# A change to a kernel

A Trainium2 kernel in raw Bass. Each change is traced through the code before it is run; then its result is given, and at the end why.

## The inputs

From the reference program:

~~~python
D_MODEL = 1024
BATCH = 1
SEQ = 512
DEPTH = 2
CHUNK = 64
Q_BLOCK = 128
N_MIXERS = 2
DIFF_HEADS = 8
DIFF_HEAD_DIM = D_MODEL // (2 * DIFF_HEADS)
SB_HEADS = 16
SB_HEAD_DIM = D_MODEL // SB_HEADS
N_GROUPS = 4
EXPERTS_PER_GROUP = 8
N_EXPERTS = N_GROUPS * EXPERTS_PER_GROUP
TOP_K = 2
EXPERT_HIDDEN = D_MODEL // 2
MOE_BLOCK = 128
RMS_EPS = 1e-6
SUBLN_EPS = 1e-5
MEM_LEN = 256
EPS = 1e-6
GLA_HEADS = 4
GLA_DV = 96
GLA_DK = 48
GLA_QK = GLA_HEADS * GLA_DK
GLA_WIDTH = GLA_HEADS * GLA_DV
GLA_GATE_RANK = 16
GLA_TAU = 16.0
GLA_CHUNK = 64
CONV_WIDTH = 256
CONV_K = 3
MLA_HEADS = 6
MLA_NOPE = 64
MLA_ROPE = 32
MLA_V = 64
MLA_Q_RANK = 256
MLA_KV_RANK = 256
MLA_WIDTH = MLA_HEADS * MLA_V
ROPE_BASE = 10000.0
D_MIX = GLA_WIDTH + CONV_WIDTH + MLA_WIDTH
MEM_HEADS = 4
MEM_HEAD_DIM = 128
MEM_INNER = MEM_HEADS * MEM_HEAD_DIM
IN_WIDTH = sum(IN_SPLITS)
_drawn_inputs = setup_inputs
def setup_inputs(seed=0):
    out = dict(first_inputs(seed))
    for name, value in second_inputs(seed + 1).items():
        if name != "x":
            out[name + "_2"] = value
    return out
def setup_inputs(seed=0):
    import zlib
    import numpy as np
    out = dict(_drawn_inputs(seed))
    spreads = {}
    factors = {'norm1_g': 3.373,
     'diff_lambda_k1': 8.0,
     'diff_lambda_q2': 8.0,
     'diff_subln_g': 3.934,
     'router_group_b': 5.185,
     'router_expert_b': 3.932,
     'gla_b_gate_2': 8.0,
     'gla_norm_2': 5.772,
     'mla_q_norm_2': 8.0,
     'mla_kv_norm_2': 8.0,
     'norm_xattn_2': 8.0,
     'norm_mem_2': 8.0,
     'norm_final_2': 2.826}
    for name, (base, spread) in spreads.items():
        noise = np.random.default_rng([zlib.crc32(name.encode()), seed]).standard_normal(out[name].shape)
        drawn = base * np.exp(spread * noise) if base else spread * noise
        out[name] = __import__('jax').numpy.asarray(drawn.astype(out[name].dtype))
    for name, factor in factors.items():
        out[name] = (out[name] * factor).astype(out[name].dtype)
    return out
~~~

## The kernel

This version passes the check below. Parts that the changes do not touch are left out, as marked.

~~~python
import math
from contextlib import ExitStack
import numpy as np
import concourse.bass as bass
from concourse import mybir
F32 = mybir.dt.float32
F32R = mybir.dt.float32r
I32 = mybir.dt.int32
ALU = mybir.AluOpType
ACT = mybir.ActivationFunctionType
AX = mybir.AxisListType.X
P = 128
D = 1024
S = 512
T = S // P
KD = D // P
DEPTH = 2
BANK = 512
BANKS = 8
SLOTS = 4
SLOT = 4096
# ... lines 22 to 24 left out
DIFF_LAMBDA_INIT = 0.8 - 0.6 * math.exp(0.0)
SB_HEADS = 16
HD = 64
# ... lines 28 to 38 left out
MEM = 256
MT = MEM // P
GH, GDK, GDV, CHUNK = 4, 48, 96, 64
GQK, GV = GH * GDK, GH * GDV
# ... lines 43 to 91 left out
        self.kind, self.arg, self.fill, self.load, self.turn, self.residual = kind, arg, fill, load, turn, residual
# ... lines 93 to 109 left out
    for what, s in attention_steps(DIFF_HEADS, AHEAD, ()):
# ... lines 111 to 114 left out
def diff_fills():
    numbered = [what_s for what_s in diff_order() if what_s[0] != "mod_rest"]
    return {what_s: n for n, what_s in enumerate(numbered)}
def gla_fill(stage, what, h, part=0):
    first = stage.fill + 16
# ... lines 120 to 129 left out
AHEAD = 2
MOD_CHUNKS = 4
# ... lines 132 to 139 stand in the diff
        kinds += [("mod", layer), ("norm", ("first1", layer)), ("qkv", layer),
                  ("diff" if layer == 0 else "stick", layer)]
# ... lines 142 to 146 left out
    for layer in range(DEPTH):
# ... lines 148 to 165 left out
    plan, last_reader, fill, seen, residual, updates, scaled, grouped, tiles = [], [], 0, {}, None, 0, 0, 0, 0
    for kind, arg in kinds:
# ... lines 168 to 181 left out
        if kind in ("attn_out", "mix_out", "x_out"):
            residual = ("fills", fill)
        if kind in ("combine", "final"):
# ... lines 185 to 188 left out
def build_program(nc, x, c, norm1_g, norm2_g, ada_w, ada_b, diff_w_in, diff_w_out,
# ... lines 190 to 196 left out
    TABLE_WIDTH = tables.shape[1]
    plan, last_reader = plan_stages()
    ctx = ExitStack()
    with ctx:
        def sbuf(name, shape, dtype=F32):
            return ctx.enter_context(nc.sbuf_tensor(name, shape, dtype))
        def semaphore(name):
            return ctx.enter_context(nc.semaphore(name))
# ... lines 205 to 209 left out
        HT, HT_R = twofold("normed_by_feature", [P, KD, S])
        BIGA, BIGA_R = twofold("projections", [P, T * 3136])
        RING, RING_R = twofold("weight_ring", [P, SLOTS, SLOT])
        X = sbuf("residual", [P, T, D])
        GB = sbuf("gates", [P, 2, D])
        SCR, SCR_R = twofold("scratch", [P, 6144])
        CON = sbuf("constants", [P, TABLE_WIDTH])
        COLS = sbuf("columns", [P, 4, KD])
        GCOL = sbuf("gain_columns", [P, 10, KD])
# ... lines 219 to 227 left out
        ones = const("ones")
# ... lines 229 to 233 left out
        LAMV = sbuf("lambda_vectors", [P, 4, HD])
        LAM = sbuf("lambda", [P, 8])
        SUBG = sbuf("subln_gain", [P, 2])
        MODC = sbuf("modulation_columns", [P, 4, KD])
        CCOL = sbuf("condition", [P, 4, KD])
# ... lines 239 to 246 left out
        ROPES = sbuf("rope_tables", [P, 5, T, ROPE // 2])
        COS, SIN, ANGLE = ROPES[:, 0], ROPES[:, 1], ROPES[:, 2:5]
        CB = ROPES.rearrange("p a t n -> p (a t n)")[:, 0:KD * 32].rearrange("p (k n) -> p k n", k=KD)
        POSI = sbuf("positions", [P, T], I32)
# ... lines 251 to 258 left out
        mod_d = nc.dram_tensor("modulation", [DEPTH, 6 * D], F32, kind="Internal").ap()
# ... lines 260 to 262 left out
        slot_loaded = [semaphore(f"slot_loaded{n}") for n in range(SLOTS)]
# ... lines 264 to 267 left out
        def full_wait(eng, n):
            eng.wait_ge(bank_full[n % BANKS], n // BANKS + 1)
        def drained_wait(eng, n):
            eng.wait_ge(bank_drained[n % BANKS], n // BANKS + 1)
        def free_wait(eng, n):
            if n >= BANKS:
                eng.wait_ge(bank_drained[n % BANKS], n // BANKS)
        def loaded_wait(eng, u):
            eng.wait_ge(slot_loaded[u % SLOTS], 16 * (u // SLOTS + 1))
        def bank(n):
            return PS[:, n % BANKS, :]
        def slot(u, width, k=KD):
            return RING[:, u % SLOTS, 0:k * width].rearrange("p (k n) -> p k n", k=k)
        def residual_wait(eng, stage, t=None):
# ... lines 282 to 293 left out
        dve_prepared = semaphore("dve_prepared")
        sumsq_ready = semaphore("sumsq_ready")
        rstd_ready = semaphore("rstd_ready")
        xn_ready = semaphore("xn_ready")
# ... lines 298 to 307 stand in the diff
        group_normed = semaphore("group_normed")
        negmax_ready = semaphore("negmax_ready")
# ... lines 310 to 349 left out
        late_inputs_in = semaphore("late_inputs_in")
# ... lines 351 to 378 left out
        YB = BIGA[:, 1536:2048]
        GE = BIGA[:, 2048:2304]
        GR = BIGA[:, 2304:2560]
        Y2 = BIGA[:, 0:8192].rearrange("p (j t n) -> p j t n", j=2, t=T)
        PART = SLOT // 2
        PART_AT = [RING[:, n // 2, PART * (n % 2):PART * (n % 2 + 1)] for n in range(2 * SLOTS)]
        PART_AT += [buf.rearrange("p a n -> p (a n)")[:, PART * n:PART * (n + 1)] for buf in (HT, XN) for n in range(2)]
# ... lines 386 to 393 stand in the diff
        VM = SCR[:, 4608:6144].rearrange("p (t h n) -> p t h n", t=T, h=MH)
        XQT = BIGA[:, 0:2048].rearrange("p (h s) -> p h s", h=XH)
        XKT = BIGA[:, 2048:3072].rearrange("p (h s) -> p h s", h=XH)
        XV = BIGA[:, 3072:4096].rearrange("p (t n) -> p t n", t=MT)
        def SA(s):
            return SCR[:, 1024 * (s % 3):1024 * (s % 3 + 1)].rearrange("p (m n) -> p m n", m=2)
# ... lines 400 to 427 left out
        def gate_piece(n):
# ... lines 429 to 431 left out
            first = (GV if j == 1 else 0) + half * width
# ... lines 433 to 463 left out
        def gains(stage):
            which, layer = stage.arg
# ... lines 466 to 469 left out
            if which == "mem":
                return MEMT, MT, GCOL[:, 8 + layer, :], None
            return X, T, GCOL[:, {"mix": 4, "xattn": 6}[which] + layer, :], None
        def lane_columns(stage, k):
            if stage.arg[0] == "first2":
                h, j = divmod(k, KD // 2)
                return slice(BANK * h + j, BANK * (h + 1), KD // 2)
# ... lines 477 to 482 stand in the diff
            b = 3 * (g % 2)
            return PS[:, b:b + 3, :].rearrange("p b n -> p (b n)")
# ... lines 485 to 487 left out
        E_BUF = [SCR[:, n * STICK_W:(n + 1) * STICK_W] for n in range(2)]
        A_BUF = [SCR[:, (2 + n) * STICK_W:(3 + n) * STICK_W] for n in range(2)]
# ... lines 490 to 495 left out
        def by_row(w, n0, n1):
            return w[:, n0:n1].rearrange("(p k) n -> p k n", p=P)
# ... lines 498 to 500 left out
            loads = whole_loads(stage)
            return [load for unit in loads for load in (unit, None)] if stage.units else loads
# ... lines 503 to 510 stand in the diff
            if stage.kind == "attn_out":
                w = diff_w_out[0] if layer == 0 else sb_w_out[0]
                return [(BANK, KD, by_chunk(w, n * BANK, (n + 1) * BANK)) for n in range(2)]
            if stage.kind == "project":
                return [(w, KD, by_row(w_in_2[layer], n, n + w)) for n, w in IN_CHUNKS]
            if stage.kind == "latent_up":
                return [(MH * MQ, 2, by_row(mla_w_uq_2[layer], 0, MH * MQ)),
# ... lines 518 to 529 left out
        def unit_width(stage, i):
            return IN_CHUNKS[i][1] if stage.kind == "project" else BANK
        def rounded_slot(u, width):
            return RING_R[:, (u % SLOTS) * SLOT:(u % SLOTS) * SLOT + KD * width].rearrange("p (k n) -> p k n", k=KD)
        def product_after(stage, steps=1):
            after = plan[plan.index(stage) + steps]
            return after if after.units else None
# ... lines 537 to 560 stand in the diff
                layer = stage.arg
                def modulation_columns(layer, quarters):
                    for q, part in quarters:
                        columns, row = MODC[:, q, :], mod_d[layer, part * D:(part + 1) * D]
                        if q < 2:
                            sp.dma_start(columns, row.rearrange("(p k) -> p k", p=P)).then_inc(mod_columns_in, 16)
                        else:
# ... lines 568 to 578 stand in the diff
                    modulation_columns(1, ((0, 0), (1, 1), (2, 3), (3, 4)))
                    residual_wait(sp, stage)
                    modulation_gates(1)
                if stage.kind == "attn_out":
                    if layer:
                        drained_wait(sp, plan[[p.kind for p in plan].index("route")].fill)
# ... lines 585 to 590 left out
                    sp.dma_start(RB[:, 0:GROUPS], router_group_b[layer].partition_broadcast(P)).then_inc(router_in, 16)
                    sp.dma_start(RB[:, GROUPS:], router_expert_b[layer].rearrange("g e -> (g e)").partition_broadcast(P)).then_inc(router_in, 16)
                if stage.kind == "final":
                    residual_wait(sp, stage)
                    g = final_norm_g if stage.arg == 0 else norm_final_2
                    sp.dma_start(GB[:, 0, :], g.partition_broadcast(P)).then_inc(gain_in, 16)
                    if stage.arg == 1:
                        for t in range(T):
                            sp.wait_ge(residual_written, stage.updates + t + 1)
                            sp.dma_start(out[0].rearrange("(t p) n -> p t n", p=P)[:, t, :], X[:, t, :]).then_inc(stored, 16)
                        sp.wait_ge(stored, 16 * T)
                if stage.kind == "project":
# ... lines 603 to 606 left out
                    sp.dma_start(GN[:, :], gla_norm_2[layer].partition_broadcast(P)).then_inc(mixer_in, 16)
                    sp.dma_start(CWT[:, :, :], conv_w_2[layer].partition_broadcast(P)).then_inc(mixer_in, 16)
                    sp.dma_start(RG[:, 0, :], mla_q_norm_2[layer].rearrange("(p k) -> p k", p=P)).then_inc(mixer_in, 16)
                    sp.dma_start(RG[:, 1, :], mla_kv_norm_2[layer].rearrange("(p k) -> p k", p=P)).then_inc(mixer_in, 16)
                for n, load in enumerate(weight_loads(stage)):
                    if load is None:
                        continue
# ... lines 614 to 638 stand in the diff
                    sp.dma_start(MEMT, mem_2[0].rearrange("(t p) n -> p t n", p=P)).then_inc(late_inputs_in, 16)
                if stage.kind == "experts":
# ... lines 641 to 650 left out
                    for n in range(2 * PARTS):
                        if n < 2 * SLOTS and n % 2 == 0:
                            u = next(u for u in range(stage.load - SLOTS, stage.load) if u % SLOTS == n // 2)
                            full_wait(sp, last_reader[u])
                        if n == 2 * SLOTS:
                            full_wait(sp, stage.fill - 3)
                            drained_wait(sp, stage.fill - 3)
# ... lines 658 to 662 left out
                    with sp.Fori(0, later_pairs) as b:
                        for i in range(2):
                            e = sp.value_load(CTRL[0:1, bass.ds(2 * b + (i + 3), 1)], min_val=0, max_val=EXPERTS - 1)
                            for n, src in enumerate(expert_parts(e)):
                                sp.wait_ge(s.used, 2 * PARTS * b + (PARTS * i + n + 1))
                                sp.dma_start(part_at(PARTS * i + n, 4 if n < 4 else 2), src).then_inc(s.loaded[PARTS * i + n], 16)
                    sp.wait_ge(experts_over, 3 * (layer + 1))
        @block.tensor
        def _(pe):
            def fill_done(last, n):
                last.then_inc(bank_full[n % BANKS], 1)
            pe.wait_ge(inputs_in, 16 * N_FIRST)
# ... lines 675 to 691 stand in the diff
                                pe.wait_ge(xn_ready, stage.tiles_before + t + 1)
                            last = pe.transpose(bank(n)[:, t * P:(t + 1) * P], XN[:, t, lane_columns(stage, k)], ident)
                        fill_done(last, n)
                def unit_ready(i):
                    loaded_wait(pe, u0 + 2 * i + 1)
# ... lines 697 to 701 left out
                def split_fill(n, out_ap, left, right):
                    free_wait(pe, n)
# ... lines 704 to 711 left out
                if stage.kind == "qkv":
                    for j in range(24):
                        if j % 4 == 0:
                            w_high, w_low = unit_ready(j // 4)
                        cols = slice((j % 4) * P, (j % 4 + 1) * P)
# ... lines 717 to 722 left out
                if stage.kind in ("xq", "xkv"):
                    norm_fill = f0 - KD
                    if stage.kind == "xq":
                        cols, v_tiles = S, 0
                    else:
                        cols, v_tiles = MEM, MT
                    w = slot(u0, BANK)
                    loaded_wait(pe, u0)
                    for j in range(XH):
                        n = f0 + j
                        free_wait(pe, n)
# ... lines 734 to 738 left out
                    for t in range(v_tiles):
                        n = f0 + XH + t
                        if t == 0:
                            loaded_wait(pe, u0 + 1)
                            w = slot(u0 + 1, BANK)
                        free_wait(pe, n)
                        for k in range(KD):
                            last = pe.matmul(bank(n), HT[:, k, t * P:(t + 1) * P], w[:, k, :], start=k == 0, stop=k == KD - 1)
                        fill_done(last, n)
                if stage.kind == "diff":
                    for n in range(f0 - BANKS, f0):
                        drained_wait(pe, n)
                    made = {what_s: f0 + n for what_s, n in diff_fills().items()}
                    for what, s in diff_order():
                        if what in ("mod", "mod_rest"):
# ... lines 754 to 767 stand in the diff
                        rows = slice(i * P, (i + 1) * P)
                        free_wait(pe, n)
                        if what in ("map0", "map1"):
                            m = HD * (what == "map1")
                            last = pe.matmul(bank(n)[:, 0:(i + 1) * P], QT[m:m + HD, h, rows], KT[m:m + HD, h, 0:(i + 1) * P], start=True, stop=True)
                        if what == "turned":
# ... lines 774 to 820 left out
                if stage.kind in ("otrans", "mtrans", "xtrans"):
# ... lines 822 to 828 left out
                    for c in range(XH if stage.kind == "xtrans" else KD):
                        n = f0 + c
                        free_wait(pe, n)
# ... lines 832 to 834 left out
                if stage.kind in ("attn_out", "mix_out") and stage.units:
                    units = [unit_ready(0)]
                    for t in range(T):
                        cols = slice(t * P, (t + 1) * P)
# ... lines 839 to 844 left out
                elif stage.kind in ("attn_out", "mix_out", "x_out"):
                    chunks = XH if stage.kind == "x_out" else KD
                    w = [slot(u0, D, XH)[:, :, h * BANK:(h + 1) * BANK] if stage.kind == "x_out" else slot(u0 + h, BANK) for h in range(2)]
                    for t in range(T):
                        for half in range(2):
                            n = f0 + 2 * t + half
                            free_wait(pe, n)
                            if t == 0:
                                loaded_wait(pe, u0 + (0 if stage.kind == "x_out" else half))
# ... lines 854 to 861 left out
                if stage.kind == "route":
                    free_wait(pe, f0)
# ... lines 864 to 870 left out
                    free_wait(pe, f0 + 1)
# ... lines 872 to 926 left out
                if stage.kind == "project":
                    for j, (_, width) in enumerate(IN_CHUNKS):
                        w_high, w_low = unit_ready(j)
                        for t in range(T):
                            n, cols = f0 + T * j + t, slice(t * P, (t + 1) * P)
# ... lines 932 to 955 left out
                if stage.kind in ("latent", "xattn"):
# ... lines 957 to 963 left out
                    for (what, s), n in made.items():
                        h, i = divmod(s, T)
                        free_wait(pe, n)
                        if what in ("turn_q", "turn_k"):
                            src = QM if what == "turn_q" else KM
# ... lines 969 to 990 left out
                if stage.kind == "gla":
                    f_glr, f_z, f_b, f_last, f_dec = f0, f0 + 1, f0 + 3, f0 + 5, f0 + 7
                    free_wait(pe, f_glr)
# ... lines 994 to 998 left out
                    for t in range(T):
                        n = f_z + t // 2
                        if t % 2 == 0:
                            free_wait(pe, n)
# ... lines 1003 to 1006 left out
                    for first, table in ((f_b, "gla_cum"), (f_last, "gla_last")):
                        for j in range(2):
                            free_wait(pe, first + j)
                            fill_done(pe.matmul(bank(first + j)[:, 0:2 * GQK], const(table), SOFT[:, 2 * j:2 * j + 2, :].rearrange("p t n -> p (t n)"), start=True, stop=True), first + j)
                    free_wait(pe, f_dec)
# ... lines 1012 to 1017 left out
                    for h in range(GH):
                        for src in (QD, KI):
                            free_wait(pe, f)
# ... lines 1021 to 1024 left out
                    def outputs(h, n):
                        free_wait(pe, n)
                        drained_wait(pe, gla_fill(stage, "scores", h))
                        pe.wait_ge(state_ready, GH * stage.turn + h + 1)
                        for t in range(T):
                            cols = slice(t * GDV, (t + 1) * GDV)
# ... lines 1031 to 1037 left out
                    for h in range(GH):
                        for part in range(2):
                            n = gla_fill(stage, "update", h, part)
                            free_wait(pe, n)
# ... lines 1042 to 1047 left out
                        free_wait(pe, n)
                        drained_wait(pe, f0 + 8 + 2 * h)
                        drained_wait(pe, f0 + 9 + 2 * h)
                        for t in range(T):
                            cols = slice(t * P, (t + 1) * P)
# ... lines 1053 to 1057 left out
                if stage.kind == "conv":
                    pe.wait_ge(conv_in, stage.turn + 1)
                    for t in range(T):
                        n = f0 + t // 2
                        if t % 2 == 0:
                            free_wait(pe, n)
# ... lines 1064 to 1071 left out
        def _(act):
            own = [0]
            def settle(instruction):
                own[0] += 1
                instruction.then_inc(act_done, 1)
                act.wait_ge(act_done, own[0])
            def drained(instruction, n):
                instruction.then_inc(bank_drained[n % BANKS], 1)
            def unit_high(stage, i):
                if i == stage.units:
                    return
                u, width = stage.load + 2 * i, unit_width(stage, i)
                loaded_wait(act, u)
# ... lines 1085 to 1096 stand in the diff
                    if src is not X:
                        act.wait_ge(late_inputs_in, 16 * (N_LATE + stage.arg[1] + 1))
                        full_wait(act, f0 - XH - 1)
                    for t in range(tiles):
                        if src is X:
# ... lines 1102 to 1104 left out
                if stage.kind == "norm":
                    _, tiles, gain, shift = gains(stage)
                    if stage.arg[0] == "first2":
                        for t in range(T):
                            act.wait_ge(xn_ready, stage.tiles_before + t + 1)
                            act.dma_start(xn_d[t * P:(t + 1) * P, :], XN[:, t, :]).then_inc(xn_stored, 16)
# ... lines 1111 to 1117 stand in the diff
                            full_wait(act, n)
                            bias = 0.0 if shift is None else shift[:, k:k + 1]
# ... lines 1120 to 1123 left out
                if stage.kind == "qkv":
# ... lines 1125 to 1131 left out
                    for j in range(0, 8, 2):
# ... lines 1133 to 1136 left out
                        drained(act.copy(V[:, j % T, (j // T) * BANK:(j // T + 1) * BANK], bank(n)), n)
# ... lines 1138 to 1214 left out
                if stage.kind == "experts":
# ... lines 1216 to 1218 left out
                    act.sem_inc(s.y_out, 1)
# ... lines 1220 to 1313 left out
        def _(pool):
            own = [0]
            def settle(instruction):
                own[0] += 1
                instruction.then_inc(pool_done, 1)
                pool.wait_ge(pool_done, own[0])
# ... lines 1320 to 1322 left out
            def silu_piece(stage, n):
                j, t, cols, gate, room = gate_piece(n)
# ... lines 1325 to 1336 left out
            def store_group(g):
                layer, cols = mod_group(g)
                pool.dma_start(mod_d[layer, cols].rearrange("(j n) -> j n", j=MOD_CHUNKS), MOD_ROW[g % 2][0:P:32, :]).then_inc(mod_stored[g % 2], 16)
            pool.wait_ge(inputs_in, 16 * N_FIRST)
            for stage in plan:
# ... lines 1342 to 1348 left out
                if stage.kind == "diff":
                    for g in range(1, MOD_GROUPS):
                        drained_wait(pool, stage.fill + diff_fills()["mod", g])
# ... lines 1352 to 1358 left out
                if stage.kind == "latent":
                    pool.wait_ge(mixer_in, 96 * (stage.turn + 1))
                    for n in range(PIECES):
                        silu_piece(stage, n)
                        if n == 2 * T - 1:
                            pool.sem_inc(pool_cleared, 1)
                if stage.kind == "gla":
# ... lines 1366 to 1368 left out
                    pool.memset(SCR[:, 3616:3616 + 2 * BANK], 0.0).then_inc(pool_cleared, 1)
# ... lines 1370 to 1379 left out
                if stage.kind == "experts":
# ... lines 1381 to 1399 left out
                    with pool.Fori(0, n_pairs) as b:
                        for i in range(2):
                            pool.wait_ge(s.scattered, 32 * b + (16 * i + 16))
                            pool.tensor_copy(ROWS_OUT[:, :], TABI[:, 1, bass.ds(2 * b + i, 1)]).then_inc(s.out_listed, 1)
                            pool.sem_inc(s.y_free, 1)
# ... lines 1405 to 1422 left out
        def _(dve):
            own = [0]
            def settle(instruction):
                own[0] += 1
                instruction.then_inc(dve_done, 1)
                dve.wait_ge(dve_done, own[0])
            def drained(instruction, n):
                instruction.then_inc(bank_drained[n % BANKS], 1)
            def unit_low_half(stage, i):
# ... lines 1432 to 1434 left out
                loaded_wait(dve, u + 1)
                dve.tensor_tensor(rounded_slot(u, width), slot(u, width), rounded_slot(u + 1, width).bitcast(F32), ALU.subtract).then_inc(unit_low, 1)
# ... lines 1437 to 1439 left out
            dve.wait_ge(inputs_in, 16 * N_FIRST)
# ... lines 1441 to 1444 left out
            dve.tensor_copy(CB, CCOL[:, 2, :].unsqueeze(2).to_broadcast([P, KD, 32])).then_inc(dve_prepared, 1)
            for stage in plan:
# ... lines 1447 to 1457 left out
                if stage.kind == "norm":
                    src, tiles, gain, shift = gains(stage)
                    dve.wait_ge(rstd_ready, stage.scaled + 1)
                    for t in range(tiles):
                        dve.tensor_scalar(XN[:, t, :], src[:, t, :], RSTD[:, t:t + 1], None, ALU.mult).then_inc(xn_ready, 1)
# ... lines 1463 to 1482 stand in the diff
                        src_ap, dst = bank(n)[:, 0:tiles * P], HT[:, k, 0:tiles * P]
                        if shift is None:
                            drained(dve.tensor_scalar(dst, src_ap, gain[:, k:k + 1], None, ALU.mult), n)
                        else:
                            drained(dve.tensor_scalar(dst, src_ap, gain[:, k:k + 1], shift[:, k:k + 1], ALU.mult, ALU.add), n)
# ... lines 1488 to 1490 left out
                if stage.kind == "final":
                    dve.wait_ge(rstd_ready, stage.scaled + 1)
# ... lines 1493 to 1498 stand in the diff
                    for j in range(8):
                        if j % T == 0:
# ... lines 1501 to 1504 left out
                    for j in range(1, 8, 2):
                        n = f0 + 16 + j
                        full_wait(dve, n)
                        drained(dve.tensor_copy(V[:, j % T, (j // T) * BANK:(j // T + 1) * BANK], bank(n)), n)
                if stage.kind == "diff":
# ... lines 1510 to 1512 left out
                    settle(dve.tensor_tensor(LAM[:, 4:5], LAM[:, 3:4], LAM[:, 2:3], ALU.subtract))
                    settle(dve.tensor_scalar_add(LAM[:, 5:6], LAM[:, 4:5], -DIFF_LAMBDA_INIT))
                    for r in range(steps + 1):
                        g, at_step = divmod(r - AHEAD - 2 - MOD_FROM, MOD_EVERY)
                        g += 1
# ... lines 1518 to 1527 stand in the diff
                            if r >= 3:
                                full_wait(dve, made["turned", r - 3])
                            for m in range(2):
                                n = made[f"map{m}", r]
                                full_wait(dve, n)
                                drained(dve.scalar_tensor_tensor(SA(r)[:, m, 0:L], const("alibi")[:, S - L:S], slope, bank(n)[:, 0:L], ALU.mult, ALU.add), n)
                            for m in range(2):
                                drained_wait(dve, made[f"map{m}", r])
                            dve.tensor_reduce(MX[:, r % 3, :], SA(r)[:, :, 0:L], AX, ALU.max, negate=True).then_inc(negmax_ready, 1)
                        s = r - 1
                        if s >= 0:
# ... lines 1539 to 1543 left out
                            dve.scalar_tensor_tensor(SA(s)[:, 0, 0:L], SA(s)[:, 1, 0:L], RCP[:, s % 3, 1:2], SA(s)[:, 0, 0:L], ALU.mult, ALU.add).then_inc(diff_ready, 1)
# ... lines 1545 to 1577 left out
                if stage.kind in ("otrans", "mtrans", "xtrans"):
                    for c in range(1, XH if stage.kind == "xtrans" else KD, 2):
                        n = f0 + c
                        full_wait(dve, n)
                        if stage.kind == "otrans":
                            drained(dve.tensor_scalar(HT[:, c, :], bank(n), SUBG[:, 1:2], None, ALU.mult), n)
# ... lines 1584 to 1586 left out
                            chunk_low_half(product_after(stage), c - 1)
                            chunk_low_half(product_after(stage), c)
                    if product_after(stage):
# ... lines 1590 to 1596 stand in the diff
                            cols = slice(half * BANK, (half + 1) * BANK)
                            full_wait(dve, n)
                            if stage.kind == "attn_out":
                                gated_y = SCR[:, 5120 + half * BANK:5120 + (half + 1) * BANK]
                                settle(dve.tensor_tensor(gated_y, bank(n), GB[:, 0, cols], ALU.mult))
                                drained(dve.tensor_tensor(X[:, t, cols], X[:, t, cols], gated_y, ALU.add), n)
                            else:
                                drained(dve.tensor_tensor(X[:, t, cols], X[:, t, cols], bank(n), ALU.add), n)
                if stage.kind == "route":
# ... lines 1606 to 1616 left out
                    drained(dve.tensor_tensor(logits, bank(f0)[:, 0:T * 36].rearrange("p (t n) -> p t n", t=T), RB[:, :].unsqueeze(1).to_broadcast([P, T, 36]), ALU.add), f0)
# ... lines 1618 to 1635 left out
                    dve.tensor_tensor(RT("assigned"), RT("assign1"), RT("assign2"), ALU.add).then_inc(assigned, 1)
# ... lines 1637 to 1656 left out
                    settle(dve.tensor_tensor(RT("first"), RT("upto"), RT("nblocks"), ALU.subtract))
                    settle(dve.scalar_tensor_tensor(RT("first"), RT("first"), EXPERTS - 1.0, const("iota")[:, 0:EXPERTS], ALU.add, ALU.subtract))
# ... lines 1659 to 1689 left out
                    drained(dve.scalar_tensor_tensor(RT("target"), raw, -1.0, RT("empty"), ALU.add, ALU.add), f0 + 2)
# ... lines 1691 to 1695 left out
                    dve.scalar_tensor_tensor(TABI[:, 1, :], RT("target"), 2.0, half, ALU.mult, ALU.add).then_inc(blocks_ready, 1)
                if stage.kind == "experts":
# ... lines 1698 to 1706 left out
                    dve.tensor_tensor(XGT, XGT, shifts_at, ALU.add).then_inc(s.rows_ready, 1)
# ... lines 1708 to 1908 left out
                if stage.kind == "conv":
                    for j in range(2):
                        n = f0 + j
                        full_wait(dve, n)
                        part = CU2[:, 2 * j:2 * j + 2, :]
# ... lines 1914 to 1936 left out
~~~

## The check

Each version is built for the chip and then run in the instruction-level simulator with its race detector on. The run must end, and the outputs must be finite and agree with the reference within bounds. A version can fail by a data race, a semaphore race, a deadlock, NaN or inf, wrong values, a read of memory that it has not written, or a refusal by the build. The simulator fills memory that was never written with NaN and refuses most reads of bytes that still belong to an earlier tile.

## Change 1, to the kernel above

~~~diff
--- before.py
+++ after.py
@@ -132,8 +132,8 @@
 MOD_GROUPS = DEPTH * 6 * D // (MOD_CHUNKS * BANK)
 MOD_EVERY = 6
 MOD_FROM = 4
-N_FIRST = 3
-N_LATE = 2 + 4 + 10
+N_FIRST = 4
+N_LATE = 2 + 4 + 9
 def plan_stages():
     kinds = []
     for layer in range(DEPTH):
@@ -298,10 +298,12 @@
         chunk_high = semaphore("chunk_high")
         chunk_low = semaphore("chunk_low")
         unit_low = semaphore("unit_low")
-        bias_row_in = [semaphore(f"bias_row_in{n}") for n in range(2)]
         mod_stored = [semaphore(f"mod_stored{n}") for n in range(2)]
         mod_columns_in = semaphore("mod_columns_in")
-        mod_weights_and_gates_in = semaphore("mod_weights_and_gates_in")
+        mod_gates_in = semaphore("mod_gates_in")
+        first_ada_in = [semaphore(f"first_ada_in{n}") for n in range(MOD_CHUNKS)]
+        bias_row_in = semaphore("bias_row_in")
+        mod_read = semaphore("mod_read")
         squares_ready = semaphore("squares_ready")
         group_sums = semaphore("group_sums")
         group_rstd = semaphore("group_rstd")
@@ -386,8 +388,9 @@
         xn_halves = xn_d.rearrange("s (h n) -> (s h) n", h=2)
         y_halves = y_d.rearrange("s (h n) -> (s h) n", h=2)
         MOD_ROW = [SCR[:, 4096 + BANK * n:4096 + BANK * (n + 1)] for n in range(2)]
-        BIAS_ROW = [SCR[:, 5120 + BANK * n:5120 + BANK * (n + 1)] for n in range(2)]
-        FIRST_ADA = [buf[:, n:n + SLOT].rearrange("p (k n) -> p k n", k=KD) for buf, n in ((BIGA, 0), (BIGA, SLOT), (BIGA, 2 * SLOT), (SCR, 0))]
+        MOD_BIAS = GB[0:1].rearrange("p a n -> p (a n)")
+        MOD_WIDTH = MOD_CHUNKS * BANK
+        FIRST_ADA = [buf[:, n:n + SLOT].rearrange("p (k n) -> p k n", k=2) for buf, n in ((BIGA, 0), (BIGA, SLOT), (BIGA, 2 * SLOT), (SCR, 0))]
         MEMT = BIGA[:, 4096:6144].rearrange("p (t n) -> p t n", t=MT)
         QM = SCR[:, 0:2304].rearrange("p (t h n) -> p t h n", t=T, h=MH)
         KM = SCR[:, 2304:4608].rearrange("p (t h n) -> p t h n", t=T, h=MH)
@@ -477,6 +480,9 @@
             return slice(k, D, KD)
         def mod_group(g):
             return g // 3, slice(g % 3 * MOD_CHUNKS * BANK, (g % 3 + 1) * MOD_CHUNKS * BANK)
+        def ada_rows(g, i):
+            layer, cols = mod_group(g)
+            return by_row(ada_w[layer], cols.start, cols.stop)[:, 2 * i:2 * i + 2, :]
         def group_stored(eng, g):
             eng.wait_ge(mod_stored[g % 2], 16 * (g // 2 + 1))
         def stick_view(g):
@@ -503,8 +509,7 @@
         def whole_loads(stage):
             layer = stage.arg
             if stage.kind == "diff":
-                return [(BANK, KD, by_row(ada_w[mod_group(g)[0]], n, n + BANK)) for g in range(1, MOD_GROUPS)
-                        for n in range(mod_group(g)[1].start, mod_group(g)[1].stop, BANK)]
+                return [(MOD_WIDTH, 2, ada_rows(g, i)) for g in range(1, MOD_GROUPS) for i in range(MOD_CHUNKS)]
             if stage.kind == "qkv":
                 w = diff_w_in[0] if layer == 0 else sb_w_in[0]
                 return [(BANK, KD, by_row(w, n * BANK, (n + 1) * BANK)) for n in range(6)]
@@ -537,24 +542,12 @@
         block = ctx.enter_context(nc.Block())
         @block.sync
         def _(sp):
-            def bias_rows(g):
+            def bias_row(g):
                 layer, cols = mod_group(g)
-                for j, n in enumerate(range(cols.start, cols.stop, BANK)):
-                    sp.dma_start(BIAS_ROW[g % 2][32 * j:32 * (j + 1), :], ada_b[layer, n:n + BANK].partition_broadcast(32)).then_inc(bias_row_in[g % 2], 16)
-            first = [(CCOL[:, 0, :], c[0].rearrange("(p k) -> p k", p=P)), (X[:, :, :], x[0].rearrange("(t p) n -> p t n", p=P)), (CON[:, :], tables)]
-            late = [
-                (SUBG[:, 0:1], diff_subln_g[0].rearrange("(p k) -> p k", p=P)),
-                (POSI[:, :], positions_2[0].rearrange("(t p) -> p t", p=P)),
-            ]
-            for n, v in enumerate((diff_lambda_q1, diff_lambda_k1, diff_lambda_q2, diff_lambda_k2)):
-                late.append((LAMV[:, n, :], v[0].partition_broadcast(P)))
-            for n, g in enumerate((norm1_g, norm2_g, norm_mix_2, norm_xattn_2, norm_mem_2)):
-                for layer in range(DEPTH):
-                    if n == 1:
-                        late.append((GCOL[:, 2 * n + layer, :].rearrange("p (h k) -> p h k", h=2), g[layer].rearrange("(h p k) -> p h k", h=2, p=P)))
-                    else:
-                        late.append((GCOL[:, 2 * n + layer, :], g[layer].rearrange("(p k) -> p k", p=P)))
-            assert (len(first), len(late)) == (N_FIRST, N_LATE)
+                sp.dma_start(MOD_BIAS, ada_b[layer:layer + 1, cols]).then_inc(bias_row_in, 16)
+            first = [(CCOL[:, 0, :], c[0].rearrange("(p k) -> p k", p=P)), (X[:, :, :], x[0].rearrange("(t p) n -> p t n", p=P)), (CON[:, :], tables),
+                     (GCOL[:, 0, :], norm1_g[0].rearrange("(p k) -> p k", p=P))]
+            assert len(first) == N_FIRST
             for dst, src in first:
                 sp.dma_start(dst, src).then_inc(inputs_in, 16)
             for stage in plan:
@@ -568,11 +561,11 @@
                             sp.dma_start(columns.rearrange("p (h k) -> p h k", h=2), row.rearrange("(h p k) -> p h k", h=2, p=P)).then_inc(mod_columns_in, 16)
                 def modulation_gates(layer):
                     for which, part in enumerate((2, 5)):
-                        sp.dma_start(GB[:, which, :], mod_d[layer, part * D:(part + 1) * D].partition_broadcast(P)).then_inc(mod_weights_and_gates_in, 16)
+                        sp.dma_start(GB[:, which, :], mod_d[layer, part * D:(part + 1) * D].partition_broadcast(P)).then_inc(mod_gates_in, 16)
                 if stage.kind == "mod" and layer == 0:
-                    for n in range(MOD_CHUNKS):
-                        sp.dma_start(FIRST_ADA[n], by_row(ada_w[0], n * BANK, (n + 1) * BANK)).then_inc(mod_weights_and_gates_in, 16)
-                    bias_rows(0)
+                    bias_row(0)
+                    for i in range(MOD_CHUNKS):
+                        sp.dma_start(FIRST_ADA[i], ada_rows(0, i)).then_inc(first_ada_in[i], 16)
                 if stage.kind == "mod" and layer == 1:
                     for g in range(3, MOD_GROUPS):
                         group_stored(sp, g)
@@ -614,25 +607,23 @@
                     width, k, src = load
                     u = stage.load + n
                     if u == SLOTS:
-                        with nc.allow_non_contiguous_dma(reason="a few positions"):
-                            for late_dst, late_src in late:
-                                sp.dma_start(late_dst, late_src).then_inc(late_inputs_in, 16)
                         group_stored(sp, 0)
                         modulation_columns(0, ((0, 0), (1, 1)))
-                    if stage.kind == "diff" and n % MOD_CHUNKS == 0:
-                        g = n // MOD_CHUNKS + 1
-                        if g == 2:
-                            drained_wait(sp, plan[0].fill)
-                        if g > 2:
-                            drained_wait(sp, stage.fill + diff_fills()["mod", g - 2])
-                        bias_rows(g)
-                    if u >= SLOTS:
+                    if stage.kind == "diff" and n == 0:
+                        full_wait(sp, plan[0].fill)
+                        bias_row(1)
+                    if stage.kind == "diff" and n >= MOD_CHUNKS:
+                        sp.wait_ge(mod_read, n - MOD_CHUNKS + 1)
+                        if n % MOD_CHUNKS == 0:
+                            bias_row(n // MOD_CHUNKS + 1)
+                    elif u >= SLOTS:
                         full_wait(sp, last_reader[u - SLOTS])
                     sp.dma_start(slot(u, width, k), src).then_inc(slot_loaded[u % SLOTS], 16)
                 if stage.kind == "diff":
                     for g in (1, 2):
                         group_stored(sp, g)
                     modulation_columns(0, ((2, 3), (3, 4)))
+                    sp.wait_ge(mod_read, MOD_CHUNKS * (MOD_GROUPS - 2) + 1)
                     modulation_gates(0)
                 if stage.kind == "xq":
                     sp.wait_ge(mixed, 3 * (stage.turn + 1))
@@ -675,17 +666,28 @@
             for stage in plan:
                 f0, u0, layer = stage.fill, stage.load, stage.arg
                 if stage.kind == "mod" and layer == 0:
-                    pe.wait_ge(dve_prepared, 1)
-                    free_wait(pe, f0)
-                    pe.wait_ge(mod_weights_and_gates_in, 16 * MOD_CHUNKS)
-                    for k in range(KD):
-                        for n in range(MOD_CHUNKS):
-                            last = pe.matmul(bank(f0)[32 * n:32 * (n + 1), :], CB[:, k, :], FIRST_ADA[n][:, k, :], start=k == 0, stop=k == KD - 1, skip_group_check=True)
-                    fill_done(last, f0)
+                    pass
+                def mod_bias(n, g):
+                    pe.wait_ge(bias_row_in, 16 * (g + 1))
+                    for m in range(MOD_CHUNKS):
+                        pe.matmul(bank(n)[32 * m:32 * (m + 1), :], ones[0:1, 0:32], MOD_BIAS[:, m * BANK:(m + 1) * BANK], start=True, stop=False, skip_group_check=True)
+                def mod_unit(n, i, w):
+                    for k in range(2):
+                        for m in range(MOD_CHUNKS):
+                            last = pe.matmul(bank(n)[32 * m:32 * (m + 1), :], CB[:, 2 * i + k, :], w[:, k, m * BANK:(m + 1) * BANK],
+                                             start=False, stop=i == MOD_CHUNKS - 1 and k == 1, skip_group_check=True)
+                    return last
                 if stage.kind == "norm":
                     _, tiles, _, _ = gains(stage)
                     for k in range(KD):
                         n = f0 + k
+                        if stage.arg == ("first1", 0) and k == KD - 1:
+                            pe.wait_ge(dve_prepared, 1)
+                            mod_bias(plan[0].fill, 0)
+                            for i in range(MOD_CHUNKS):
+                                pe.wait_ge(first_ada_in[i], 16)
+                                last = mod_unit(plan[0].fill, i, FIRST_ADA[i])
+                            fill_done(last, plan[0].fill)
                         free_wait(pe, n)
                         for t in range(tiles):
                             if k == 0:
@@ -754,14 +756,15 @@
                             n, u = made["mod", s], u0 + MOD_CHUNKS * (s - 1)
                             if what == "mod":
                                 free_wait(pe, n)
-                                for m in range(MOD_CHUNKS):
-                                    loaded_wait(pe, u + m)
-                            for k in range(0, KD // 2) if what == "mod" else range(KD // 2, KD):
-                                for m in range(MOD_CHUNKS):
-                                    last = pe.matmul(bank(n)[32 * m:32 * (m + 1), :], CB[:, k, :], slot(u + m, BANK)[:, k, :], start=k == 0, stop=k == KD - 1,
-                                                     skip_group_check=True)
+                                mod_bias(n, s)
+                            for i in (0, 1) if what == "mod" else (2, 3):
+                                loaded_wait(pe, u + i)
+                                last = mod_unit(n, i, slot(u + i, MOD_WIDTH, 2))
+                                if i < MOD_CHUNKS - 1:
+                                    last.then_inc(mod_read, 1)
                             if what == "mod_rest":
                                 fill_done(last, n)
+                                pe.sem_inc(mod_read, 1)
                             continue
                         n = made[what, s]
                         h, i = divmod(s, T)
@@ -1085,12 +1088,28 @@
                 if u + 1 >= SLOTS:
                     full_wait(act, last_reader[u + 1 - SLOTS])
                 act.copy(rounded_slot(u + 1, width), slot(u, width)).then_inc(slot_loaded[(u + 1) % SLOTS], 16)
+            late = [
+                (SUBG[:, 0:1], diff_subln_g[0].rearrange("(p k) -> p k", p=P)),
+                (POSI[:, :], positions_2[0].rearrange("(t p) -> p t", p=P)),
+            ]
+            for n, v in enumerate((diff_lambda_q1, diff_lambda_k1, diff_lambda_q2, diff_lambda_k2)):
+                late.append((LAMV[:, n, :], v[0].partition_broadcast(P)))
+            for n, g in enumerate((norm1_g, norm2_g, norm_mix_2, norm_xattn_2, norm_mem_2)):
+                for layer in range(DEPTH):
+                    if n == 1:
+                        late.append((GCOL[:, 2 * n + layer, :].rearrange("p (h k) -> p h k", h=2), g[layer].rearrange("(h p k) -> p h k", h=2, p=P)))
+                    elif n or layer:
+                        late.append((GCOL[:, 2 * n + layer, :], g[layer].rearrange("(p k) -> p k", p=P)))
+            assert len(late) == N_LATE
+            with nc.allow_non_contiguous_dma(reason="a few positions"):
+                for dst, src in late:
+                    act.dma_start(dst, src).then_inc(late_inputs_in, 16)
             act.wait_ge(inputs_in, 16 * N_FIRST)
             act.activation(CCOL[:, 1, :], CCOL[:, 0, :], ACT.Exp, scale=-1.0).then_inc(act_prepared, 1)
             for stage in plan:
                 f0, layer = stage.fill, stage.arg
                 if stage.kind == "qkv" and layer == 0:
-                    act.wait_ge(dve_prepared, 2)
+                    act.wait_ge(dve_prepared, 3)
                     act.activation(LAM[:, 2:4], LAM[:, 0:2], ACT.Exp).then_inc(act_prepared, 1)
                 if stage.kind in ("norm", "final"):
                     src, tiles = (X, T) if stage.kind == "final" else gains(stage)[0:2]
@@ -1111,7 +1130,7 @@
                     if product_after(stage):
                         unit_high(product_after(stage), 0)
                     if stage.arg == ("first1", 0):
-                        act.wait_ge(dve_prepared, 3)
+                        act.wait_ge(dve_prepared, 2)
                     for k in range(KD):
                         n = f0 + k
                         if k % 2 == 0:
@@ -1463,20 +1482,13 @@
                     product = product_after(stage)
                     if stage.arg == ("first1", 0):
                         full_wait(dve, plan[0].fill)
-                        dve.wait_ge(bias_row_in[0], 16 * MOD_CHUNKS)
-                        drained(dve.tensor_tensor(MOD_ROW[0], bank(plan[0].fill), BIAS_ROW[0], ALU.add), plan[0].fill)
-                        dve.wait_ge(late_inputs_in, 16 * N_LATE)
-                        settle(dve.tensor_tensor(LAMV[:, 0, :], LAMV[:, 0, :], LAMV[:, 1, :], ALU.mult))
-                        settle(dve.tensor_tensor(LAMV[:, 2, :], LAMV[:, 2, :], LAMV[:, 3, :], ALU.mult))
-                        dve.reduce_sum(LAM[:, 0:1], LAMV[:, 0, :], AX)
-                        dve.reduce_sum(LAM[:, 1:2], LAMV[:, 2, :], AX).then_inc(dve_prepared, 1)
-                        settle(dve.tensor_scalar(SUBG[:, 1:2], SUBG[:, 0:1], 1.0 - DIFF_LAMBDA_INIT, None, ALU.mult))
+                        drained(dve.tensor_copy(MOD_ROW[0], bank(plan[0].fill)), plan[0].fill)
                     if product:
                         unit_low_half(product, 0)
                     if stage.arg == ("first1", 0):
                         dve.wait_ge(mod_columns_in, 32)
                         shift_and_gain(0, 0).then_inc(dve_prepared, 1)
-                        dve.wait_ge(dve_prepared, 3)
+                        dve.wait_ge(dve_prepared, 2)
                     for k in range(1, KD, 2):
                         n = f0 + k
                         full_wait(dve, n)
@@ -1493,6 +1505,13 @@
                     dve.wait_ge(gain_in, 16 * (stage.turn + 1))
                     for t in range(T):
                         dve.scalar_tensor_tensor(X[:, t, :], X[:, t, :], RSTD[:, t:t + 1], GB[:, 0, :], ALU.mult, ALU.mult).then_inc(residual_written, 1)
+                if stage.kind == "qkv" and layer == 0:
+                    dve.wait_ge(late_inputs_in, 16 * N_LATE)
+                    settle(dve.tensor_tensor(LAMV[:, 0, :], LAMV[:, 0, :], LAMV[:, 1, :], ALU.mult))
+                    settle(dve.tensor_tensor(LAMV[:, 2, :], LAMV[:, 2, :], LAMV[:, 3, :], ALU.mult))
+                    dve.reduce_sum(LAM[:, 0:1], LAMV[:, 0, :], AX)
+                    dve.reduce_sum(LAM[:, 1:2], LAMV[:, 2, :], AX).then_inc(dve_prepared, 1)
+                    settle(dve.tensor_scalar(SUBG[:, 1:2], SUBG[:, 0:1], 1.0 - DIFF_LAMBDA_INIT, None, ALU.mult))
                 if stage.kind == "qkv":
                     unit_low_half(stage, 1)
                     unit_low_half(stage, 2)
@@ -1518,10 +1537,9 @@
                         if at_step == 0 and 1 <= g < MOD_GROUPS:
                             n = made["mod", g]
                             full_wait(dve, n)
-                            dve.wait_ge(bias_row_in[g % 2], 16 * MOD_CHUNKS * (g // 2 + 1))
                             if g >= 2:
                                 group_stored(dve, g - 2)
-                            drained(dve.tensor_tensor(MOD_ROW[g % 2], bank(n), BIAS_ROW[g % 2], ALU.add), n)
+                            drained(dve.tensor_copy(MOD_ROW[g % 2], bank(n)), n)
                         if r < steps:
                             h, i = divmod(r, T)
                             L, slope = P * (i + 1), 2.0 ** (-8.0 * (h + 1) / DIFF_HEADS)
@@ -1590,7 +1608,7 @@
                         unit_low_half(product_after(stage), 1)
                 if stage.kind in ("attn_out", "mix_out", "x_out"):
                     if stage.kind == "attn_out":
-                        dve.wait_ge(mod_weights_and_gates_in, 16 * MOD_CHUNKS + 32 * (layer + 1))
+                        dve.wait_ge(mod_gates_in, 32 * (layer + 1))
                     for t in range(T):
                         for half in range(2):
                             n = f0 + 2 * t + half
~~~

### Trace

1. Hunks in order.
 - Constants: N_FIRST becomes 4 and N_LATE becomes 15.
 - Semaphores: `mod_gates_in`, `first_ada_in[4]` and `mod_read` are new, and `bias_row_in` becomes one semaphore instead of a list of two.
 - Views: `MOD_BIAS` is partition 0 of GB; `FIRST_ADA` becomes `k=2` by 2048.
 - `ada_rows` and `whole_loads` now cut the modulation weights by row chunks instead of columns.
 - SP: `bias_row`, the first loads, the `mod_read` waits and the gates.
 - PE: the first modulation fill moves inside the norm, at k = 7; bias matmuls open each fill; diff units increment `mod_read`.
 - ACT: it issues the late loads; its `dve_prepared` targets change.
 - DVE: lambda work moves to qkv; bias adds become copies; the gate wait is renamed.

2. Shapes. `by_row` gives [128, 8, 2048], and `[:, 2*i:2*i+2, :]` gives [128, 2, 2048], which is 4096 elements, exactly SLOT. `slot(u, MOD_WIDTH, 2)` is also 4096. Row p*8+2i+k pairs with `CB[:, 2 * i + k, :]`, built from CCOL with the same `(p k)` split. For i=0 it covers k 0,1; for i=3 it covers 6,7. All eight row chunks are used once.

3. Does opening with a bias matmul lose sums? Four matmuls with `start=True` write partitions 0-31, 32-63, 64-95 and 96-127 of one bank, 512 columns each. The Trainium skill (PSUM) states that the clear is per bank and quadrant, so the four groups are independent. Units then use `start=False` and accumulate. The left operand is `ones[0:1, 0:32]`, one row, and the right is [1, 512] at partition 0; both are in SBUF and fp32. The exact width of `ones` is not printed. Accumulation closes.

4. Late count: 2 + 4 + (10 - 1) = 15, since `elif n or layer` skips only norm1 layer 0. That one is GCOL[:, 0, :] in `first`, covered by `inputs_in` at 64. First is four entries. DVE's lambda work waits `16 * N_LATE` = 240 itself. The memory wait on ACT, `16 * (N_LATE + stage.arg[1] + 1)`, follows the constant.

5. Do the `dve_prepared` values fit? CB brings 1, `shift_and_gain(0, 0)` brings 2, and the second `reduce_sum` in qkv brings 3. ACT waits 2 in the first norm and 3 before `LAM[:, 2:4]`. DVE reaches the qkv block without needing ACT's Exp. ACT waits at 3 before its qkv drains, while DVE's lambda block precedes its `unit_low_half` calls, so no cycle appears.

6. Does moving fill 0 behind transposes 0..6 deadlock? `plan[0].fill` is 0, in bank 0; norm fills 1..7 take banks 1..7 and fill 8 takes bank 0. PE completes fill 0, then `free_wait` for fill 8 needs one drain of bank 0. DVE does that by `full_wait(dve, plan[0].fill)` and the copy, before any wait on modulation columns. Fills 1..7 are first tenants, so PE reaches k = 7 needing only XN and the loads. SP's `group_stored(sp, 0)` comes after the first ADA loads are issued. No cycle.

7. Bias row lifetime. Row 0 goes out at the mod stage. `bias_row(1)` follows `full_wait(sp, plan[0].fill)`, after the four readers. For g=2, n=4 waits `mod_read` >= 1, the completion of unit 0 of group 1, issued after the bias matmuls; the Trainium skill (TensorE) has matmuls complete in program order. The last, g=5, at n=16 waits 13. Gates wait 4*4+1 = 17, unit 0 of group 5. PE waits 16*(g+1), and each next increment is issued after the previous wait. This closes for GB.

8. Slot reuse by `mod_read`. The condition for n >= 4 is `sp.wait_ge(mod_read, n - MOD_CHUNKS + 1)`, replacing the removed `full_wait(sp, last_reader[u - SLOTS])`. n=4 waits 1, n=5 waits 2, n=6 waits 3, n=7 waits 4, n=19 waits 16. Unit n overwrites the slot of unit n-4. Units 0, 1 and 2 increment by `last.then_inc(mod_read, 1)`, on completion of their last matmul.

9. What stands behind the fourth increment? For i=3 no `then_inc(mod_read)` is attached; the code is `fill_done(last, n)` followed by `pe.sem_inc(mod_read, 1)`. `fill_done` attaches only `bank_full`. The `sem_inc` is a separate instruction with no wait on that `bank_full` in front of it on PE. The Trainium skill (PSUM) says that a trailing sequencer increment waits only for dispatch of earlier instructions, not completion, and calls such an increment no completion signal.

10. Follow it for n=7. Unit 3 of group 1 is read by eight matmuls of 512 columns, and the increment is the next PE instruction. It can post while those matmuls, and even unit 2's, are in flight. If it posts with unit 2 done, `mod_read` is 4 and SP starts the DMA of unit 7 into the slot that unit 3's matmuls still read. Nothing else holds SP, because the `elif` removes the `full_wait` for n >= 4. The same holds at n=11, 15 and 19. That is a write against a read without an ordering edge.

11. Could the count also be ambiguous? With unit 2 unfinished, the early `sem_inc` could supply the third count, meeting the n=6 wait before unit 2's matmuls end. So one wait can be met by two increments, a semaphore-race reading of the same line. Other printed engines use `settle`, an increment plus a wait, where their own completion matters, so same-engine issue order is not taken as completion there. The other printed `sem_inc` lines have left-out neighbours and do not decide this.

12. Remaining places. `MOD_ROW` copies keep `full_wait` and `group_stored`. DVE waits 32*(layer+1) on `mod_gates_in`, two DMAs a layer. FIRST_ADA is reused only after fill 0: ACT's wait for `dve_prepared` 2 and DVE's own `full_wait` follow it. These close.

13. Forecast. The numbers, counts and waits elsewhere agree. The weak access is the DMA of units 7, 11, 15 and 19 into a slot whose release rests on `pe.sem_inc`, not tied to matmul completion. If the detector treats that increment as dispatch only, a data race on the weight ring is the first report, with a semaphore race from the same line next in likelihood. If it treats PE's queue as ordering the increment after the matmuls, the version passes.

Verdict before the run: it fails with a data race (chance of passing: 42 in 100).

### Result

The version failed with a semaphore race.

~~~text
SemaphoreRace: PE (I-1379) increments semaphore 142:mod_read from 3 to 4 and is not ordered after SP (I-85)'s wait for it >= 1, which can be met by PE (I-1338) (incremented it to 1) and also by this update: on hardware the wait may pass after either.
~~~

## Trying a fix

Steps 9 and 11 found it: I-1379 is the first group's `pe.sem_inc(mod_read, 1)`, 3 to 4, able to meet I-85's wait for 1 in place of I-1338, unit 0's matmul increment. Unit 3's release needs a completion: `bank_full` supplies it without stalling PE, leaving three `mod_read` counts per group.

~~~diff
--- before.py
+++ after.py
@@ -614,7 +614,11 @@
                         bias_row(1)
                     if stage.kind == "diff" and n >= MOD_CHUNKS:
-                        sp.wait_ge(mod_read, n - MOD_CHUNKS + 1)
-                        if n % MOD_CHUNKS == 0:
-                            bias_row(n // MOD_CHUNKS + 1)
+                        g, i = divmod(n, MOD_CHUNKS)
+                        if i == MOD_CHUNKS - 1:
+                            full_wait(sp, stage.fill + diff_fills()["mod", g])
+                        else:
+                            sp.wait_ge(mod_read, (MOD_CHUNKS - 1) * (g - 1) + i + 1)
+                        if i == 0:
+                            bias_row(g + 1)
                     elif u >= SLOTS:
                         full_wait(sp, last_reader[u - SLOTS])
@@ -624,5 +628,5 @@
                         group_stored(sp, g)
                     modulation_columns(0, ((2, 3), (3, 4)))
-                    sp.wait_ge(mod_read, MOD_CHUNKS * (MOD_GROUPS - 2) + 1)
+                    sp.wait_ge(mod_read, (MOD_CHUNKS - 1) * (MOD_GROUPS - 2) + 1)
                     modulation_gates(0)
                 if stage.kind == "xq":
@@ -765,5 +769,4 @@
                             if what == "mod_rest":
                                 fill_done(last, n)
-                                pe.sem_inc(mod_read, 1)
                             continue
                         n = made[what, s]
~~~

Every remaining `mod_read` increment belongs to a matmul, and those complete in order. Units 4, 5 and 6 wait for 1, 2 and 3, unit 7 for group 1's full bank; unit 16 waits for 10 and the gates for 13, the first unit of group 5. The new risk is the count arithmetic, which closes. The first failure may have hidden another fault in the moved late loads or lambda work, whose neighbouring lines are partly left out. Chance of passing: 83 in 100.

The patched version passed the check.

The run shows that the message is gone and that the check reports no other failure; the patched version was not run on a chip. The patch cures the fault: each release now rests on a matmul's completion. It adds no PE wait and keeps the early release for three of four units, while the fourth waits for `bank_full`, as all did before. The removed line was the only `pe.sem_inc` in the printed code; the `sem_inc` lines on ACT and Pool have left-out neighbours and were not judged. The count hunks were tested only together.

## Why change 1 failed

The deciding rule is in the Trainium skill (PSUM): a semaphore increment that is its own sequencer instruction waits only for earlier work to be dispatched, so nothing ordered the fourth count after unit 0's. Before the change, `full_wait(sp, last_reader[u - SLOTS])` guarded the slots through an increment attached to a matmul, and `drained_wait` guarded the bias rows.

A chip is exposed too: by that rule an early count can let SP overwrite a weight slot, or `MOD_BIAS`, while matmuls still read it. The damage itself is not run.

The trace in hindsight. Steps 9 to 11 reached the faulty line and its rule, but step 13 ranked "a data race on the weight ring" first. Step 11 tested the double reading only against the n = 6 wait. It did not carry it back to the n = 4 wait `sp.wait_ge(mod_read, n - MOD_CHUNKS + 1)` for 1, SP's first wait on `mod_read`. The printed code puts no PE wait on SP's passing of that wait before the `sem_inc`, so the semaphore itself was ambiguous before any unsafe slot load had to be considered.

Step 7 is false where it says "This closes for GB": `bias_row(2)` follows that same ambiguous wait, and the gates' wait for 17 rests on counts that include four `sem_inc` instructions. Step 8 lists the targets and the attached increments correctly; it does not ask whether the standalone count can meet the lower targets. Step 13 also left open that "PE's queue" might order the increment, though step 9 had already cited the rule against it. Its claim that the waits elsewhere agree is false as well: it names only the loads of units 7, 11, 15 and 19, while the bias rows and the gates also rest on `mod_read` waits that the standalone counts can affect. No separate second fault showed; the slot overwrite has the same cause and is gone in the patched version.

To carry over. When one semaphore mixes increments attached to matmuls with a standalone `sem_inc` on PE, test the standalone one against every earlier wait on that semaphore, beginning with the lowest target, because it may post before the matmuls issued ahead of it complete.
